# A change to a kernel

A Trainium2 kernel in raw Bass. Each change is traced through the code before it is run; then its result is given, and at the end why.

## The inputs

From the reference program:

~~~python
D_MODEL = 1024
BATCH = 1
SEQ = 1024
DEPTH = 1
GRID_W = 64
NORM_EPS = 1e-6
NEG_INF = -1e30
HY_D = D_MODEL // 4
HY_EMB = 33
HY_BANDS = (HY_EMB - 1) // 2
HY_FFN = 64
HY_MIN_DECAY = math.log(1e-2) / 1.5
HY_MAX_DECAY = math.log(1e-2) / 0.3
RW_N = 64
RW_D = D_MODEL // 2
RW_H = RW_D // RW_N
RW_W_LORA = 64
RW_A_LORA = 64
RW_G_LORA = 128
RW_GN_EPS = 64e-5
NA_HD = 64
NA_D = D_MODEL // 4
NA_H = NA_D // NA_HD
NA_KR = 8
NA_KC = 16
MIX_D = HY_D + RW_D + NA_D
IN_SIZES = (3 * HY_D, 3 * RW_D, RW_G_LORA, 2 * RW_W_LORA, 2 * RW_A_LORA, 3 * NA_D)
IN_D = sum(IN_SIZES)
MOE_GROUPS = 4
MOE_PER_GROUP = 8
MOE_EXPERTS = MOE_GROUPS * MOE_PER_GROUP
MOE_TOPK = 2
MOE_FF = 512
MOE_BLOCK = 256
kernel_name = 'hybrid_hyena_rwkv7_natten_hmoe_encoder'
~~~

The reference program's inputs, by name, type and shape:

~~~text
x: float32 [1, 1024, 1024]
norm1_g: float32 [1, 1024]
w_in: float32 [1, 1024, 3456]
hy_conv_w: float32 [1, 3, 768]
hy_conv_b: float32 [1, 768]
hy_w1: float32 [1, 33, 64]
hy_b1: float32 [1, 64]
hy_w2: float32 [1, 64, 64]
hy_b2: float32 [1, 64]
hy_w3: float32 [1, 64, 64]
hy_b3: float32 [1, 64]
hy_wout: float32 [1, 64, 512]
hy_freq: float32 [1, 64]
hy_skip: float32 [1, 256]
rw_mu: float32 [1, 3, 2, 512]
rw_w0: float32 [1, 2, 512]
rw_w2: float32 [1, 2, 64, 512]
rw_a0: float32 [1, 2, 512]
rw_a2: float32 [1, 2, 64, 512]
rw_kk: float32 [1, 512]
rw_ka: float32 [1, 512]
rw_rk: float32 [1, 8, 64]
rw_g2: float32 [1, 128, 512]
rw_ln_w: float32 [1, 512]
rw_ln_b: float32 [1, 512]
na_rpb: float32 [1, 4, 15, 31]
w_out: float32 [1, 1024, 1024]
norm2_g: float32 [1, 1024]
moe_wg: float32 [1, 1024, 4]
moe_bg: float32 [1, 4]
moe_we: float32 [1, 1024, 32]
moe_be: float32 [1, 32]
moe_w1: float32 [1, 32, 1024, 512]
moe_w3: float32 [1, 32, 1024, 512]
moe_w2: float32 [1, 32, 512, 1024]
norm_f_g: float32 [1024]
~~~

## The kernel

This version passes the check below. Parts that the changes do not touch are left out, as marked.

~~~python
import math
import numpy as np
import concourse.bass as bass
from concourse import mybir
from contextlib import ExitStack, contextmanager
class Memory:
    pass
F32 = mybir.dt.float32
F32R = mybir.dt.float32r
I32 = mybir.dt.int32
U32 = mybir.dt.uint32
ALU = mybir.AluOpType
# ... lines 13 to 15 left out
P = 128
D = 1024
L = 1024
KD = D // P
NT = L // P
HALF = 512
HY_D, RW_D, NA_D = D // 4, D // 2, D // 4
IN_D = 3 * HY_D + 3 * RW_D + 128 + 128 + 128 + 3 * NA_D
CT = IN_D // P
T_HY, T_R, T_K, T_V = 0, 6, 10, 14
T_G, T_W, T_A, T_Q, T_NK, T_NV = 18, 19, 20, 21, 23, 25
EPS = 1e-6
# ... lines 28 to 52 left out
for _p in range(PAIRS):
    ORDER += [T_R + _p, T_K + _p, T_V + _p]
ORDER += [T_HY + _c for _c in range(6)] + [T_Q, T_Q + 1, T_NK, T_NK + 1, T_NV, T_NV + 1]
LATE = 21
def front(nc, A, S, sem):
    ctx = ExitStack()
# ... lines 59 to 76 stand in the diff
        kept_a, kept_v = sem("kept_a"), sem("kept_v")
        late = sb("f_late", [P, 4, L])
        halves = late.rearrange("p t (h c) -> p (t h) c", h=2)
        pos, act = S.proj[0:33, T_R + 3, :], S.proj[0:64, T_K + 3, :]
        arg, turns = S.proj[0:64, T_V + 3, :], S.proj[0:64, T_V + 2, :]
# ... lines 82 to 89 left out
        pm = bank[4:6]
        pf = bank[6:8]
        pn = bank[6]
        fil_in, layer, arg_ready, sine = sem("f_in"), sem("f_layer"), sem("f_arg_ready"), sem("f_sine")
# ... lines 94 to 96 left out
        work = S.proj[:, T_Q:CT, :].rearrange("p t (h c) -> p (t h) c", h=2)
# ... lines 98 to 103 left out
        zw = bank[4:6]
        ssq, kinv, bonus, gated = bank[6][:, 0:8], bank[6], bank[6], bank[7]
        par = S.rpar
        par_in, lora, mid0 = sem("r_par_in"), sem("r_lora_in"), sem("r_mid0")
# ... lines 108 to 117 left out
        span = lambda u: (u // 2, u % 2 * HF)
        pcol = lambda pair, c: par[:, pair, c:c + 1]
        with nc.Block() as block:
            @block.sync
# ... lines 122 to 131 stand in the diff
                    if i == 15:
                        e.wait_ge(f_stored, 32)
                    if LATE <= i < LATE + PAIRS:
                        e.wait_ge(shifted, 6 * (i - LATE) + 6)
                    if i >= LATE + PAIRS:
                        e.wait_ge(w_low, i - PAIRS + 1)
                    if i >= 4:
                        e.wait_ge(w_high, i - 3)
                    e.dma_start(raw(i), A["w_in"][ORDER[i]]).then_inc(w_in[i % 4], 16)
# ... lines 141 to 151 left out
                def others(u):
# ... lines 153 to 155 left out
                    for d in range(2):
                        e.wait_ge(ra_done, 2 * u + d + 1)
                        store(u, d, OP_A, ea2[d], a_out)
                        e.wait_ge(b_done, 2 * u + d + 1)
# ... lines 160 to 173 stand in the diff
                for g in range(2 * CT):
                    if g % 2 == 0 and g // 2 + 3 < CT:
                        load(g // 2 + 3)
                    if g == G0 + 2:
# ... lines 178 to 184 left out
                        others(u - 1)
                for out in (a_out, b_out, r_out, k_out):
                    e.wait_ge(out, 32 * UNITS)
                for out in v_out:
# ... lines 189 to 204 stand in the diff
                        e.wait_ge(w_low, i + 1)
                        if i >= 2:
                            e.wait_ge(kept_a, i - 1)
                            e.wait_ge(kept_v, i - 1)
                    cut = slice(h * HALF, (h + 1) * HALF)
                    for k in range(KD):
                        m = split_matmul(e, pp[j][h][:, :], (wh[j][:, k, :], wl[j][:, k, :]),
                                         (xh[:, k, cut], xl[:, k, cut]), k == 0, k == KD - 1)
                    m.then_inc(p_full, 1)
                def filter_layer(n):
                    if n == 0:
                        e.wait_ge(fil_in, 16 * 7)
                    else:
                        e.wait_ge(sine, n)
                    w, src = (w1, w2, w3)[n], pos if n == 0 else act
                    for h in range(2):
                        m = e.matmul(pm[h][0:64, :], w, src[:, h * HALF:(h + 1) * HALF], start=True, stop=True)
                    m.then_inc(layer, 1)
                def filter_taps(t):
                    if t == 0:
                        e.wait_ge(sine, 3)
                    if t >= 2:
                        e.wait_ge(windowed, t - 1)
                    e.matmul(pf[t % 2][:, :], act[:, t * P:(t + 1) * P], wout, start=True, stop=True).then_inc(f_raw, 1)
# ... lines 229 to 260 left out
                def spread(u):
                    e.wait_ge(kinv_ready, u + 1)
                    for t in range(4):
                        for h in range(2):
                            m = e.matmul(kinv[h * 64:h * 64 + 64, t * P:(t + 1) * P],
                                         small[:, t, h:h + 1].to_broadcast([P, 64]), S.ident[:, :], start=True, stop=True)
                    m.then_inc(kinv_full, 1)
                def bonuses(u):
# ... lines 269 to 281 stand in the diff
                    if s == 0 and 1 <= u <= UNITS:
                        bonuses(u - 1)
                    if 0 <= u < UNITS:
                        if s < 2:
# ... lines 286 to 290 left out
            @block.scalar
            def _(e):
                def high_x(t):
                    e.wait_ge(turned, t + 1)
# ... lines 295 to 314 stand in the diff
                        e.wait_ge(rest_done, UNITS)
# ... lines 316 to 327 stand in the diff
                def middle(u):
                    p, at = span(u)
                    if u == 0:
                        e.wait_ge(mid0, 1)
# ... lines 332 to 336 left out
                    e.activation(rr, S.proj[:, T_R + p, at:at + HF], ACT.Identity, scale=pcol(p, C_MID)).then_inc(mid_r, 1)
                    if u >= 1:
                        e.wait_ge(kk_free, u)
                    e.activation(kk, S.proj[:, T_K + p, at:at + HF], ACT.Identity, scale=pcol(p, C_MID + 1)).then_inc(mid_k, 1)
# ... lines 341 to 343 left out
                    e.activation(vv[u % 2], S.proj[:, T_V + p, at:at + HF], ACT.Identity, scale=pcol(p, C_MID + 2)).then_inc(mid_v, 1)
# ... lines 345 to 351 left out
                def key_squares(u):
# ... lines 353 to 356 left out
                    e.activation(kn, kk, ACT.Square, scale=pcol(p, C_KK)).then_inc(sq_done, 1)
# ... lines 358 to 375 left out
                def key_root(u):
                    e.wait_ge(kmax, u + 1)
                    e.activation(small[:, :, :], small[:, :, :], ACT.Sqrt).then_inc(kroot, 1)
# ... lines 379 to 381 left out
                    e.activation(x2[1], gated[:, :], ACT.Copy).then_inc(gate_done, 1)
                def gate_out(u):
                    p, at = span(u)
# ... lines 385 to 403 stand in the diff
                            e.activation(sq[t % 2], fl[t % 2].rearrange("p d c -> p (d c)"), ACT.Square).then_inc(squared, 1)
                    if g == 12:
                        e.wait_ge(norm_eps, 1)
                        e.activation(S.norm[:, :], S.norm[:, :], ACT.Sqrt).then_inc(norm_root, 1)
# ... lines 408 to 424 left out
                    if g == G0 + 4 * UNITS:
                        gate_out(UNITS - 1)
                        keep(LATE)
                keep(CT - 1)
# ... lines 429 to 438 left out
            def _(e):
                def low_x(t):
                    e.wait_ge(x_high, t + 1)
                    for q in range(2):
                        cut = (slice(None), slice(4 * q, 4 * q + 4), slice(t * P, (t + 1) * P))
# ... lines 444 to 462 stand in the diff
                                    ).then_inc(w_low, 1)
                def keep(i):
                    t = ORDER[i]
# ... lines 466 to 472 stand in the diff
                    for h in range(2):
                        e.tensor_scalar(arg[:, h * HALF:(h + 1) * HALF], pm[h][0:64, :], fb[:, n:n + 1], fb[:, 3:4],
                                        ALU.add, ALU.mult)
                    e.drain()
                    e.tensor_scalar(turns, arg, 1.0 / TWO_PI, ROUND, ALU.mult, ALU.add)
                    e.drain()
                    e.tensor_scalar(turns, turns, -ROUND, None, ALU.add)
                    e.drain()
                    e.scalar_tensor_tensor(out=arg, in0=turns, scalar=-PI2_HI, in1=arg, op0=ALU.mult, op1=ALU.add)
                    e.drain()
                    e.scalar_tensor_tensor(out=arg, in0=turns, scalar=-PI2_LO, in1=arg, op0=ALU.mult, op1=ALU.add)
                    e.drain()
                    e.tensor_scalar(arg, arg, float(np.float32(3.1415925)), -float(np.float32(3.1415925)),
                                    ALU.min, ALU.max).then_inc(arg_ready, 1)
                def filter_taps(t):
                    b = t % 2
                    e.wait_ge(f_raw, t + 1)
                    if t >= 2:
                        e.wait_ge(squared, t - 1)
                    e.tensor_tensor(fl[b][:, :, :], pf[b][:, :].rearrange("p (d c) -> p d c", d=2),
                                    bcast(window[:, t, :], 2), ALU.mult).then_inc(windowed, 1)
                    e.drain()
                    e.tensor_tensor(fsum[:, t, :], fl[b][:, 0, :], fl[b][:, 1, :], ALU.add)
                    e.tensor_tensor(fdif[:, t, :], fl[b][:, 0, :], fl[b][:, 1, :], ALU.subtract).then_inc(combined, 1)
                    e.drain()
                def filter_norm():
# ... lines 499 to 501 left out
                    e.reciprocal(S.norm[:, :], S.norm[:, :])
                    e.drain()
                    e.tensor_scalar(S.norm[:, :], S.norm[:, :], 1.0 / L, None, ALU.mult).then_inc(f_done, 1)
                def parameters():
# ... lines 506 to 513 left out
                    e.sem_inc(mid0, 1)
                def shifts(u):
                    p, at = span(u)
                    e.drain()
                    for o, t, c, ready in ((rr, T_R, MU_R, mid_r), (kk, T_K, MU_K, mid_k), (vv[u % 2], T_V, MU_V, mid_v)):
# ... lines 519 to 521 left out
                        if u % 2 == 0 and t == T_R:
# ... lines 523 to 528 left out
                def outputs(u):
                    p, at = span(u)
                    out = S.proj[:, T_K + p, at:at + HF]
# ... lines 532 to 557 left out
                def keys(u):
# ... lines 559 to 565 left out
                    e.reciprocal(small[:, :, :], small[:, :, :]).then_inc(kinv_ready, 1)
# ... lines 567 to 575 left out
                def products(u):
# ... lines 577 to 581 left out
                    for d in range(2):
                        e.tensor_tensor(a2[d], a2[d], kn, ALU.mult)
                        e.scalar_tensor_tensor(out=ea2[d], in0=kn, scalar=-1.0, in1=ea2[d], op0=ALU.mult, op1=ALU.mult
                                               ).then_inc(ra_done, 1)
                        e.drain()
                        e.tensor_tensor(a2[d], a2[d], en2[d], ALU.mult).then_inc(b_done, 1)
# ... lines 588 to 608 stand in the diff
                    if 0 <= u < UNITS:
                        if s == 0:
                            shifts(u)
                            if u >= 1:
# ... lines 613 to 615 left out
                    if g == G0 + 4 * UNITS:
                        outputs(UNITS - 1)
                        keep(LATE)
                keep(CT - 1)
def hyena(nc, A, S, sem):
    ctx = ExitStack()
    with ctx:
        sb = lambda n, s, t=F32: ctx.enter_context(nc.sbuf_tensor(n, s, t))
        ps = lambda n, s: ctx.enter_context(nc.psum_tensor(n, s, F32))
# ... lines 625 to 634 left out
        with c1:
# ... lines 636 to 640 left out
            with nc.Block() as block:
# ... lines 642 to 649 left out
                def _(e):
                    e.wait_ge(z_ready, 2)
                    for n in range(2 * HY_C):
# ... lines 653 to 655 left out
                        for q in range(4):
                            m = e.transpose(pz[n % 2][:, q, :], zc[:, c, h + 2 * P * q:h + 2 * P * (q + 1) - 1:2], S.ident[:, :])
# ... lines 658 to 699 left out
        py = [ps(f"h_py{j}", [P, HALF]) for j in range(4)]
# ... lines 701 to 813 left out
def attention(nc, A, S, sem):
    ctx = ExitStack()
    with ctx:
        sb = lambda n, s, t=F32: ctx.enter_context(nc.sbuf_tensor(n, s, t))
        ps = lambda n, s: ctx.enter_context(nc.psum_tensor(n, s, F32))
# ... lines 819 to 843 left out
        with nc.Block() as block:
            @block.sync
            def _(e):
                e.dma_start(bias[:, :, :, :], A["na_bias"]).then_inc(par_in, 16)
                e.dma_start(band[:, :], A["na_band"]).then_inc(par_in, 16)
                e.dma_start(S.mix[:, 2:2 + PAIRS, :], S.proj[:, T_K:T_K + PAIRS, :]).then_inc(bonus_in, 16)
                e.wait_ge(bonus_in, 16)
            @block.gpsimd
            def _(e):
# ... lines 853 to 860 left out
                with e.Fori(0, ROWS) as r:
                    for p in range(NPAIR):
                        e.wait_ge(s_full[p], r + 1)
                        q = S.proj[:, T_Q + p, ds(r * HD, HD)]
# ... lines 865 to 868 left out
            def _(e):
                for s in range(0, ROWS - 1):
                    if s >= 2:
                        e.wait_ge(v_kept, s - 1)
                    for p in range(NPAIR):
                        m = e.transpose(t_ps[s % 2][:, p, :], S.proj[:, T_NV + p, s * HD:s * HD + P], S.ident[:, :])
                    m.then_inc(v_turned, 1)
                e.wait_ge(v_kept, ROWS - 1)
                def scores(p, n, s):
                    e.wait_ge(q_ready[p], n + 1)
                    e.matmul(s_ps[p][:, :], qd[p][:, :], S.proj[:, T_NK + p, ds(s * HD, KR * HD)],
                             start=True, stop=True).then_inc(s_full[p], 1)
                def row(r, s, next_s):
                    for p in range(NPAIR):
                        e.wait_ge(exps[p], r + 1)
                        for c in range(4):
                            m = e.transpose(t_ps[p][:, c, :], sc[p][:, c * P:(c + 1) * P], S.ident[:, :])
# ... lines 886 to 896 left out
                    for p in range(NPAIR):
                        e.wait_ge(o_kept[p], r + 1)
                        e.transpose(f_ps[p][:, :], od[p][:, :], S.ident[:, :]).then_inc(f_full[p], 1)
                for p in range(NPAIR):
                    e.sem_inc(s_full[p], 1)
# ... lines 902 to 907 left out
            def _(e):
# ... lines 909 to 922 left out
                def totals(r):
                    e.drain()
                    for p in range(NPAIR):
                        e.wait_ge(exps[p], r + 1)
                        e.reciprocal(inv[:, p:p + 1], tot[:, p:p + 1])
# ... lines 928 to 949 left out
            def _(e):
                with e.Fori(0, ROWS) as r:
                    for p in range(NPAIR):
                        e.wait_ge(top_ready[p], r + 1)
                        e.activation(sc[p][:, :], sc[p][:, :], ACT.Exp, bias=top[:, p:p + 1],
                                     accum_out=tot[:, p:p + 1]).then_inc(exps[p], 1)
# ... lines 956 to 965 left out
def rwkv_scan(nc, A, S, sem):
    ctx = ExitStack()
    with ctx:
        sb = lambda n, s, t=F32: ctx.enter_context(nc.sbuf_tensor(n, s, t))
        ps = lambda n, s: ctx.enter_context(nc.psum_tensor(n, s, F32))
# ... lines 971 to 976 left out
        y = room(T_K, 8).rearrange("p (d n c) -> p d n c", d=2, n=TILES)
# ... lines 978 to 994 left out
        bank = [t.rearrange("p (q c) -> p q c", q=4) for t in (*xb, *thb, *w)]
# ... lines 996 to 999 left out
        gb = [t.rearrange("p (d k c) -> p d k c", d=2, k=2) for t in w[0:2]]
# ... lines 1001 to 1009 left out
        with nc.Block() as block:
# ... lines 1011 to 1019 left out
            def _(e):
                for h in range(2):
                    e.activation(eye[hs[h], :], S.ident[hs[h], hs[h]], ACT.Copy)
# ... lines 1023 to 1036 left out
        g_full, g_kept, turned, tm_kept = sem("s_g_full"), sem("s_g_kept"), sem("s_turned"), sem("s_tm_kept")
# ... lines 1038 to 1048 left out
        with nc.Block() as block:
# ... lines 1050 to 1062 left out
            def _(e):
# ... lines 1064 to 1133 left out
                def products(f, g, back):
# ... lines 1135 to 1141 left out
                    for d in range(2):
                        for k, s in ((0, OP_B), (1, OP_K)):
                            for h, c in quarters:
                                i = mm(gb[h][hs[c], d, k, :], op[j][hs[h], g, d, s, hs[c]],
                                       op[j][hs[h], g, d, OP_R:OP_A + 1, hs[c]], start=True, stop=True)
                    i.then_inc(g_full, 1)
                def turn(f, g, back):
# ... lines 1149 to 1153 left out
                    for d in range(2):
                        for s in range(OP_A, N_OP):
                            for h, c in quarters:
                                i = mm(trb[h][hs[c], d, s - OP_A, :], op[j][hs[h], g, d, s, hs[c]], S.ident[hs[h], hs[h]],
                                       start=True, stop=True)
                    i.then_inc(turned, 1)
# ... lines 1160 to 1227 left out
            def _(e):
# ... lines 1229 to 1243 left out
                def products(f, g):
                    e.wait_ge(g_full, f * 2 + (g + 1))
                    for h in range(2):
                        i = e.tensor_tensor(rec[f % 2][:, g, h, :, S_BR * CH:SLOTS * CH].rearrange("p d (k c) -> p d k c", k=2),
                                            gb[h][:, :, :, :], bcast(mask[:, :, :], 2, 2), ALU.mult)
# ... lines 1249 to 1281 left out
                e.sem_inc(c_kept, 1)
                steps(first, step, last)
            @block.scalar
            def _(e):
# ... lines 1286 to 1296 left out
                def turned_kept(f):
                    j = f % 2
                    for g in range(GP):
                        e.wait_ge(turned, f * 2 + (g + 1))
# ... lines 1301 to 1350 left out
        root_ready, yt_full, y_normed, wo_in = sem("s_root"), sem("s_yt_full"), sem("s_y_normed"), sem("s_wo_in")
        with nc.Block() as block:
# ... lines 1353 to 1364 left out
            def _(e):
# ... lines 1366 to 1374 left out
                def scale(p):
# ... lines 1376 to 1381 left out
                    e.wait_ge(root_ready, p + 1)
                    e.reciprocal(st, st)
                    e.drain()
                    e.tensor_tensor(yy, yy, st.unsqueeze(2).to_broadcast([P, 2 * NT, CH]), ALU.mult).then_inc(y_normed, 1)
                def gate(p):
                    for q in range(2):
# ... lines 1388 to 1390 left out
                        e.tensor_tensor(t, bank[2 * p + q][:, :, :].rearrange("p t c -> p (t c)"),
                                        S.proj[:, T_R + p, cut], ALU.mult)
# ... lines 1393 to 1403 left out
            def _(e):
                for p in range(PAIRS):
                    e.wait_ge(centred, p + 1)
                    e.activation(y[:, 1, p * NT:(p + 1) * NT, :], y[:, 0, p * NT:(p + 1) * NT, :], ACT.Square
                                 ).then_inc(squared, 1)
                    e.wait_ge(eps_ready, p + 1)
                    e.activation(stat[:, p % 2, 1, :], stat[:, p % 2, 1, :], ACT.Sqrt).then_inc(root_ready, 1)
            @block.tensor
            def _(e):
                for p in range(PAIRS):
                    e.wait_ge(y_normed, p + 1)
                    for q in range(2):
                        for t in range(4):
                            m = e.transpose(bank[2 * p + q][:, t, :], y[:, 0, p * NT + 4 * q + t, :], S.ident[:, :])
# ... lines 1418 to 1429 left out
def output_and_router(nc, A, S, sem):
    ctx = ExitStack()
    with ctx:
        sb = lambda n, s, t=F32: ctx.enter_context(nc.sbuf_tensor(n, s, t))
        ps = lambda n, s: ctx.enter_context(nc.psum_tensor(n, s, F32))
# ... lines 1435 to 1437 left out
        gb = sb("o_g", [P, D])
# ... lines 1439 to 1441 left out
        junk = S.proj[:, 14, :]
        at = lambda n, s, t: nc.alloc_sbuf_tensor_at(n, s, F32R, offset=S.proj_at + t * L * 4)
        wh, wl = sb("o_wh", [P, KD, D], F32R), at("o_wl", [P, KD, D], WO_T)
# ... lines 1445 to 1448 left out
        ss, rs = sb("o_ss", [P, 2]), sb("o_rs", [P, 2])
        acc = [[ps(f"o_acc{j}{h}", [P, HALF]) for h in range(2)] for j in range(2)]
        tp = [ps(f"o_tp{j}", [P, 4, P]) for j in range(2)]
        lg = ps("o_lg", [P, NL])
        par_in = sem("o_par_in")
        x_in = [sem(f"o_x_in{j}") for j in range(2)]
        acc_full = sem("o_acc_full")
        x2_ready, squares, mean_ready, root_ready = sem("o_x2"), sem("o_sq"), sem("o_mean"), sem("o_root")
        h2_ready, h2_stored, turned, kept = sem("o_h2"), [sem("o_h2_stored0", True), sem("o_h2_stored1", True)], sem("o_turned"), sem("o_kept")
        lg_full, lg_kept, h2_turned = sem("o_lg_full"), sem("o_lg_kept"), sem("o_h2_turned")
        with nc.Block() as block:
            @block.sync
            def _(e):
                e.dma_start(wr[:, :, :], A["w_router"]).then_inc(par_in, 16)
                e.dma_start(br[:, :], A["b_router"].to_broadcast([P, NL])).then_inc(par_in, 16)
                e.dma_start(gb[:, :], A["norm2_g"].to_broadcast([P, D])).then_inc(par_in, 16)
                for t in range(NT):
                    if t >= 2:
                        e.wait_ge(x2_ready, t - 1)
                    e.dma_start(xin[t % 2], A["x"][t * P:(t + 1) * P, :]).then_inc(x_in[t % 2], 16)
# ... lines 1469 to 1476 left out
            def _(e):
# ... lines 1478 to 1491 left out
                for t in range(NT):
# ... lines 1493 to 1498 left out
                    for k in range(KD):
                        m = e.transpose(tp[k // 4][:, k % 4, :], h2[b][:, k * P:(k + 1) * P], S.ident[:, :])
                    m.then_inc(turned, 1)
                    e.wait_ge(turned, t + 1)
                    e.sem_inc(h2_turned, 1)
# ... lines 1504 to 1512 left out
            def _(e):
                def low(t):
                    e.wait_ge(m_high, t + 1)
                    e.tensor_tensor(ml[t % 2], token_tile(t), mh[t % 2].bitcast(F32), ALU.subtract).then_inc(m_low, 1)
                low(0)
# ... lines 1518 to 1520 left out
                low(1)
                e.wait_ge(par_in, 48)
                for t in range(NT):
                    b = t % 2
                    e.wait_ge(acc_full, t + 1)
                    e.wait_ge(x_in[b], 16 * (t // 2 + 1))
# ... lines 1527 to 1530 left out
                    e.wait_ge(squares, t + 1)
                    e.tensor_scalar(rs[:, b:b + 1], ss[:, b:b + 1], 1.0 / D, EPS, ALU.mult, ALU.add).then_inc(mean_ready, 1)
                    e.wait_ge(root_ready, t + 1)
                    e.reciprocal(rs[:, b:b + 1], rs[:, b:b + 1])
# ... lines 1535 to 1538 left out
                    e.scalar_tensor_tensor(out=h2[b], in0=S.x2[:, t, :], scalar=rs[:, b:b + 1], in1=gb[:, :],
                                           op0=ALU.mult, op1=ALU.mult).then_inc(h2_ready, 1)
                    if t + 2 < NT:
                        low(t + 2)
                    e.wait_ge(turned, t + 1)
                    if t >= 2:
                        e.wait_ge(lg_full, t - 1)
                    e.tensor_copy(h2t[b][:, 0:4, :], tp[0][:, :, :]).then_inc(kept, 1)
# ... lines 1547 to 1549 left out
            def _(e):
                def high(t):
                    e.activation(mh[t % 2], token_tile(t), ACT.Copy).then_inc(m_high, 1)
                high(0)
                for k in range(KD):
                    e.activation(wh[:, k, :], wo[:, k, :], ACT.Copy).then_inc(w_high, 1)
                high(1)
                for t in range(NT):
# ... lines 1558 to 1560 left out
                    e.activation(junk, S.x2[:, t, :], ACT.Square, accum_out=ss[:, b:b + 1]).then_inc(squares, 1)
                    e.wait_ge(mean_ready, t + 1)
                    e.activation(rs[:, b:b + 1], rs[:, b:b + 1], ACT.Sqrt).then_inc(root_ready, 1)
                    if t + 2 < NT:
                        e.wait_ge(m_low, t + 1)
                        high(t + 2)
                    e.wait_ge(turned, t + 1)
                    if t >= 2:
                        e.wait_ge(lg_full, t - 1)
                    e.activation(h2t[b][:, 4:8, :], tp[1][:, :, :], ACT.Copy).then_inc(kept, 1)
def expert_room(S):
    flat = S.proj[:, 8:CT, :].rearrange("p c t -> p (c t)")
# ... lines 1573 to 1581 left out
    of = A[("moe_w1", "moe_w3", "moe_w2")[n]]
    e.dma_start(room[n][j], of[ds(which, 1), :, :, :].rearrange("o p k c -> (o p) k c")).then_inc(done, 16)
def route(nc, A, S, sem, w_in):
    ctx = ExitStack()
    with ctx:
        sb = lambda n, s, t=F32: ctx.enter_context(nc.sbuf_tensor(n, s, t))
        ps = lambda n, s: ctx.enter_context(nc.psum_tensor(n, s, F32))
# ... lines 1589 to 1611 left out
        places, scattered, rows_in, rowf, turned = (sem("q_places"), sem("q_scattered", True), sem("q_rows_in"),
# ... lines 1613 to 1616 left out
        with nc.Block() as block:
# ... lines 1618 to 1641 left out
            def _(e):
# ... lines 1643 to 1649 left out
                e.transpose(pi[:, :], idrowf[:, :], S.ident[0:BLOCKS, 0:BLOCKS]).then_inc(turned, 1)
# ... lines 1651 to 1657 left out
            def _(e):
# ... lines 1659 to 1757 left out
                e.wait_ge(turned, 1)
                e.tensor_copy(S.ids[:, 0:BLOCKS], pi[:, :])
def experts(nc, A, S, sem, w_in):
    ctx = ExitStack()
    with ctx:
        sb = lambda n, s, t=F32: ctx.enter_context(nc.sbuf_tensor(n, s, t))
        ps = lambda n, s: ctx.enter_context(nc.psum_tensor(n, s, F32))
# ... lines 1765 to 1773 left out
        xt = yo[1][:, :].rearrange("p (k c) -> p k c", c=P)
        tp = [ps(f"e_tp{j}", [P, 4, P]) for j in range(2)]
        ph = [ps(f"e_ph{j}", [P, FF]) for j in range(2)]
        pa = ps("e_pa", [P, KF, P])
        py = [ps(f"e_py{j}", [P, HALF]) for j in range(2)]
        idx_ready, x_in, x_used = sem("e_idx_ready"), [sem("e_x_in0", True), sem("e_x_in1", True)], sem("e_x_used")
        turned, x_high, x_low, silu, act_ready = sem("e_turned"), sem("e_x_high"), sem("e_x_low"), sem("e_silu"), sem("e_act_ready")
        a_turned, a_kept, y_kept = sem("e_a_turned"), sem("e_a_kept"), sem("e_y_kept")
        high, low, used, down_done = sem("e_high"), sem("e_low"), sem("e_used"), sem("e_down_done")
# ... lines 1783 to 1797 left out
        with nc.Block() as block:
            @block.sync
            def _(e):
                with e.Fori(1, NP) as i:
                    for j in range(2):
                        n = i * 2 + (j - 2)
                        for k, (done, count) in enumerate(((low, n * PIECES + RING), (low, n * PIECES + PIECES),
                                                           (down_done, n + 1))):
                            e.wait_ge(done, count)
                            e.sem_inc(passed, 1)
                            load_matrix(e, A, room, k, j, i * 2 + j, w_in[j][k])
            @block.gpsimd
            def _(e):
                e.sem_inc(x_used, 2)
                def gather(j, b, n, half_n):
# ... lines 1813 to 1815 left out
                    e.sem_inc(stepped, 1)
                    e.indirect_dma_start(xg[j], None, S.h2d,
                                         bass.IndirectOffsetOnAxis(ap=idx[j][:, :], axis=0)).then_inc(x_in[j], 16)
# ... lines 1819 to 1821 left out
                e.wait_ge(x_in[0], NP * 16)
                e.wait_ge(x_in[1], NP * 16)
            @block.tensor
            def _(e):
                def turn(j, half_n):
                    e.wait_ge(x_in[j], half_n * 16 + 16)
                    for k in range(KD):
                        m = e.transpose(tp[k // 4][:, k % 4, :], xg[j][:, k:D:KD], S.ident[:, :])
                    m.then_inc(turned, 1)
                def up(j, n, s):
                    e.wait_ge(low, n * PIECES + (s + 1))
# ... lines 1833 to 1837 left out
                def expert(j, n, half_n, next_half):
# ... lines 1839 to 1844 left out
                    if next_half is not None:
                        e.wait_ge(x_low, n + 2)
# ... lines 1847 to 1854 left out
                    e.wait_ge(w_in[j][2], half_n * 16 + 16)
# ... lines 1856 to 1863 left out
                e.wait_ge(x_low, 1)
# ... lines 1865 to 1868 left out
            def _(e):
                def split(j, s):
                    e.activation(rh[s % RING][:, :], piece(j, s), ACT.Copy).then_inc(high, 1)
                def rows(j, n):
                    e.wait_ge(turned, n + 1)
                    e.sem_inc(x_used, 1)
# ... lines 1875 to 1877 left out
                def expert(j, n, half_n, next_half):
# ... lines 1879 to 1885 left out
                    def ahead(s):
                        if next_half is not None:
                            if s in (0, 4):
                                e.wait_ge(w_in[1 - j][s // 4], next_half * 16 + 16)
# ... lines 1890 to 1903 left out
                    e.sem_inc(passed, 1)
                    e.dma_start(S.ys[ds(n, 1), :, :].rearrange("o p d -> (o p) d"), yo[j][:, :]).then_inc(stored[j], 16)
                e.sem_inc(stored[0], 16)
                e.sem_inc(stored[1], 16)
                e.sem_inc(y_kept, 2)
                e.wait_ge(w_in[0][0], 16)
# ... lines 1910 to 1912 left out
                e.wait_ge(w_in[0][1], 16)
# ... lines 1914 to 1920 left out
            def _(e):
                def split(j, s, count):
                    e.wait_ge(high, count)
                    e.tensor_tensor(rl[s % RING][:, :], piece(j, s), rh[s % RING][:, :].bitcast(F32), ALU.subtract
                                    ).then_inc(low, 1)
                def rows(j, n):
# ... lines 1927 to 1930 left out
                    m.then_inc(x_low, 1)
                def expert(j, n, half_n, next_half):
# ... lines 1933 to 1946 left out
                    e.tensor_copy(yo[j][:, HALF:D], py[1][:, :]).then_inc(y_kept, 1)
# ... lines 1948 to 1953 left out
        v = [sem(f"f_{n}", n == "x_in") for n in ("idx", "x_in", "w_in", "turned", "kept", "h_full", "silu", "act", "a_turned",
# ... lines 1955 to 1962 left out
        with nc.Block() as block:
            @block.sync
            def _(e):
                def body(b):
                    e.wait_ge(f_st, b * 16 + 16)
                    e.sem_inc(passed, 1)
                    owner = e.value_load(owner_at[0:1, ds(b, 1)], min_val=0, max_val=EXPERTS - 1)
                    load_expert(e, A, room, 0, owner, (f_w, f_w, f_w))
                e.sem_inc(f_st, 16)
                beyond(e, body)
            @block.gpsimd
            def _(e):
                def body(b):
# ... lines 1976 to 1978 left out
                    e.sem_inc(stepped, 1)
# ... lines 1980 to 2007 left out
            def _(e):
                def body(b):
                    e.wait_ge(f_turned, b + 1)
                    e.tensor_copy(xt[:, 0:4, :], tp[0][:, :, :])
                    e.tensor_copy(xt[:, 4:8, :], tp[1][:, :, :]).then_inc(f_kept, 1)
# ... lines 2013 to 2018 left out
                    e.tensor_copy(yo[0][:, HALF:D], py[1][:, :]).then_inc(f_yk, 1)
                beyond(e, body)
            @block.scalar
            def _(e):
                def body(b):
# ... lines 2024 to 2026 left out
                    e.sem_inc(passed, 1)
# ... lines 2028 to 2030 left out
def combine(nc, A, S, sem, out):
    ctx = ExitStack()
    with ctx:
        sb = lambda n, s, t=F32: ctx.enter_context(nc.sbuf_tensor(n, s, t))
        gb = S.proj[:, 8, :]
        NB = 3
        ya = [[S.proj[:, 9 + 2 * j + k, :] for k in range(2)] for j in range(NB)]
        junk = S.proj[:, 16, :]
        ss, rs = sb("z_ss", [P, NT]), sb("z_rs", [P, NT])
        par_in, stored = sem("z_par_in"), sem("z_stored")
        y_in = [sem(f"z_y_in{j}", True) for j in range(NB)]
        summed, squares, mean_ready, root_ready, normed = (sem("z_summed"), sem("z_squares"), sem("z_mean"),
                                                           sem("z_root"), sem("z_normed"))
        with nc.Block() as block:
            @block.sync
            def _(e):
                e.dma_start(gb, A["norm_f_g"].to_broadcast([P, D])).then_inc(par_in, 16)
# ... lines 2048 to 2061 left out
            def _(e):
# ... lines 2063 to 2070 left out
                for t in range(NT):
                    if t + 1 < NT:
                        add(t + 1)
                    e.wait_ge(squares, t + 1)
                    e.tensor_scalar(rs[:, t:t + 1], ss[:, t:t + 1], 1.0 / D, EPS, ALU.mult, ALU.add).then_inc(mean_ready, 1)
                    e.wait_ge(root_ready, t + 1)
# ... lines 2077 to 2081 left out
            def _(e):
                for t in range(NT):
                    e.wait_ge(summed, 2 * t + 2)
                    e.drain()
                    e.activation(junk, S.x2[:, t, :], ACT.Square, accum_out=ss[:, t:t + 1]).then_inc(squares, 1)
                    e.wait_ge(mean_ready, t + 1)
                    e.activation(rs[:, t:t + 1], rs[:, t:t + 1], ACT.Sqrt).then_inc(root_ready, 1)
# ... lines 2089 to 2092 left out
        def sem(name, kept=False):
            s = (whole if kept else ctx).enter_context(nc.semaphore(name))
            if not kept:
                used.append(s)
            return s
# ... lines 2098 to 2103 left out
def program(nc, A, out):
    ctx = ExitStack()
    with ctx:
        sb = lambda n, s, t=F32: ctx.enter_context(nc.sbuf_tensor(n, s, t))
        S = Memory()
        S.proj = sb("proj", [P, CT, L])
        S.proj_at = nc.sbuf_base - CT * L * 4
        S.ident, S.ones = sb("ident", [P, P]), sb("ones", [P, 1])
        S.rpar = sb("rpar", [P, PAIRS, N_PAR])
        S.carry = sb("carry", [P, PAIRS, 2, NCH])
        S.norm = sb("hy_norm", [P, HY_C])
        S.x2 = S.proj[:, 0:NT, :]
        dram = lambda n, s, t=F32: nc.dram_tensor(n, s, t, kind="Internal").ap()
        S.ops = dram("scan_operands", (PAIRS, 2, NT, P, N_OP, P))
        S.filter = dram("hyena_filter", (P, 2, NT, HY_D))
        S.h2d = dram("h2_rows", (L, D))
        S.tok = dram("token_of_place", (BLOCKS * BLK, 1), U32)
        S.ys = dram("expert_rows", (BLOCKS, BLK, D))
        with semaphores(nc, ctx) as sem:
            front(nc, A, S, sem)
        S.logits, S.gate = sb("logits", [P, NT, NL]), sb("gate", [P, NT, 2])
        S.place = sb("place", [P, NT, 2], U32)
        S.ids = sb("ids", [P, BLOCKS + 1], U32)
        S.over = sb("over", [P, OVER + 1], I32)
        S.mix = sb("mix", [P, KD, L])
# ... lines 2129 to 2136 left out
        with semaphores(nc, ctx) as sem:
            w_in = [[sem(f"w{m}_in_{j}") for m in (1, 3, 2)] for j in range(2)]
            route(nc, A, S, sem, w_in)
            experts(nc, A, S, sem, w_in)
# ... lines 2141 to 2217 left out
    I = {name: np.asarray(a) for name, a in inputs.items()}
# ... lines 2219 to 2224 left out
    A = {name[3:]: nc.dram_tensor(name, a.shape, mybir.dt.from_np(a.dtype), kind="ExternalInput").ap()
         for name, a in arrays.items()}
# ... lines 2227 to 2230 left out
~~~

## The check

Each version is built for the chip and then run in the instruction-level simulator with its race detector on. The run must end, and the outputs must be finite and agree with the reference within bounds. A version can fail by a data race, a semaphore race, a deadlock, NaN or inf, wrong values, a read of memory that it has not written, or a refusal by the build. The simulator fills memory that was never written with NaN and refuses most reads of bytes that still belong to an earlier tile.

## Change 1, to the kernel above

~~~diff
--- before.py
+++ after.py
@@ -59,18 +59,21 @@
     with ctx:
         sb = lambda n, s, t=F32: ctx.enter_context(nc.sbuf_tensor(n, s, t))
         ps = lambda n, s: ctx.enter_context(nc.psum_tensor(n, s, F32))
-        xt = [S.proj[:, CT - 1 - j, :] for j in range(2)]
-        junk, gb = S.proj[:, CT - 3, :], S.proj[:, CT - 4, :]
-        ss, rs = sb("a_ss", [P, 2]), sb("a_rs", [P, 2])
+        xt = [S.proj[:, t, :] for t in (T_R + 1, T_R + 2, T_K + 1, T_K + 2, T_V + 1, T_Q, T_Q + 1, T_NK)]
+        junk, gb = S.proj[:, T_NK + 1, :], S.proj[:, T_NV, :]
+        ss, rs = sb("a_ss", [P, NT]), sb("a_rs", [P, NT])
         xh, xl = sb("a_xh", [P, KD, L], F32R), sb("a_xl", [P, KD, L], F32R)
         wh, wl = ([sb(f"a_{n}{j}", [P, KD, P], F32R) for j in range(2)] for n in ("wh", "wl"))
         raw_at = lambda i: ORDER[i] if i < LATE else T_V + (i - LATE) % PAIRS
         raw = lambda i: S.proj[:, raw_at(i), :].rearrange("p (k c) -> p k c", c=P)
         bank = [ps(f"a_b{j}", [P, HALF]) for j in range(8)]
         pp = [bank[0:2], bank[2:4]]
-        tp = [[bank[b].rearrange("p (q c) -> p q c", q=4) for b in two] for two in ((6, 7), (0, 1))]
-        x_in, w_in = [sem(f"x_in{j}") for j in range(2)], [sem(f"w_in{j}") for j in range(4)]
-        g_in, x_free = sem("g_in"), sem("x_free")
+        tp = [[bank[b].rearrange("p (q c) -> p q c", q=4) for b in two] for two in ((6, 7), (4, 5))]
+        half_tiles = [(0, 0), (1, 0), (0, 1), (1, 1)] + [(i, h) for i in range(2, CT) for h in range(2)]
+        full = lambda i, h: half_tiles.index((i, h)) + 1
+        both = lambda i: max(full(i, 0), full(i, 1))
+        x_in, w_in = [sem(f"x_in{j}") for j in range(NT)], [sem(f"w_in{j}") for j in range(4)]
+        g_in = sem("g_in")
         squares, mean_ready, root_ready = sem("squares"), sem("mean_ready"), sem("root_ready")
         x_normed, turned, x_high, x_low = sem("x_normed"), sem("turned"), sem("x_high"), sem("x_low")
         w_high, w_low, p_full = sem("w_high"), sem("w_low"), sem("p_full")
@@ -122,10 +125,6 @@
             def _(e):
                 e.dma_start(S.ident[:, :], A["ident"]).then_inc(g_in, 16)
                 e.dma_start(gb, A["norm1_g"].to_broadcast([P, D])).then_inc(g_in, 16)
-                for t in range(NT):
-                    if t >= 2:
-                        e.wait_ge(x_free, t - 1)
-                    e.dma_start(xt[t % 2], A["x"][t * P:(t + 1) * P, :]).then_inc(x_in[t % 2], 16)
                 def load(i):
                     if i == 11:
                         e.wait_ge(f_done, 1)
@@ -160,14 +159,16 @@
                         store(u, d, OP_B, a2[d], b_out)
                         e.wait_ge(k_done, 2 * u + d + 1)
                         store(u, d, OP_K, en2[d], k_out)
-                load(0)
-                load(1)
+                for t in range(NT):
+                    e.dma_start(xt[t], A["x"][t * P:(t + 1) * P, :]).then_inc(x_in[t], 16)
+                    if t in (2, 4):
+                        load(t // 2 - 1)
                 for to, of in ((pos, "hy_pos"), (w1, "hy_w1"), (w2, "hy_w2"), (w3, "hy_w3"), (fb, "hy_fb"), (wout, "hy_wout")):
                     e.dma_start(to, A[of]).then_inc(fil_in, 16)
                 e.dma_start(window, A["hy_decay"].rearrange("(t p) c -> p t c", p=P)).then_inc(fil_in, 16)
                 load(2)
                 e.dma_start(par[:, :, 0:C_MID], A["rw_par"]).then_inc(par_in, 16)
-                e.wait_ge(x_normed, NT)
+                e.wait_ge(turned, NT)
                 e.dma_start(reset, A["rw_reset"][:, 0:HF]).then_inc(par_in, 16)
                 e.dma_start(heads[:, :], A["rw_heads"]).then_inc(par_in, 16)
                 e.dma_start(lw[:, :, :], A["rw_lora"][0]).then_inc(lora, 16)
@@ -189,16 +190,13 @@
                     e.wait_ge(out, 16 * UNITS)
             @block.tensor
             def _(e):
-                for t in range(NT):
+                def turn_x(t):
                     e.wait_ge(x_normed, t + 1)
                     if t >= 2:
                         e.wait_ge(x_low, t - 1)
                     for k in range(KD):
-                        m = e.transpose(tp[t % 2][k // 4][:, k % 4, :], xt[t % 2][:, k * P:(k + 1) * P], S.ident[:, :])
+                        m = e.transpose(tp[t % 2][k // 4][:, k % 4, :], xt[t][:, k * P:(k + 1) * P], S.ident[:, :])
                     m.then_inc(turned, 1)
-                    e.wait_ge(turned, t + 1)
-                    e.sem_inc(x_free, 1)
-                e.wait_ge(x_low, NT)
                 def half_tile(i, h):
                     j = i % 2
                     if h == 0:
@@ -269,13 +267,23 @@
                     e.wait_ge(kk_free, u + 1)
                     e.wait_ge(pb_done, u + 1)
                     e.matmul(bonus[:, :], heads[:, :], x2[0], start=True, stop=True).then_inc(bon_full, 1)
+                for t in range(5):
+                    turn_x(t)
+                e.wait_ge(x_low, 4)
                 for g in range(2 * CT):
-                    half_tile(g // 2, g % 2)
-                    if g in (1, 3, 5):
-                        filter_layer(g // 2)
-                    if g in (7, 8, 9, 10):
-                        filter_taps(2 * (g - 7))
-                        filter_taps(2 * (g - 7) + 1)
+                    if g == 2:
+                        e.wait_ge(x_low, NT)
+                    half_tile(*half_tiles[g])
+                    if g == 0:
+                        turn_x(5)
+                        turn_x(6)
+                    if g == 1:
+                        turn_x(7)
+                    if g in (2, 4, 6):
+                        filter_layer(g // 2 - 1)
+                    if g in (8, 9, 10, 11):
+                        filter_taps(2 * (g - 8))
+                        filter_taps(2 * (g - 8) + 1)
                     if g == 12:
                         filter_norm()
                     u, s = divmod(g + 1 - G0, 4)
@@ -295,20 +303,17 @@
                     for q in range(2):
                         m = e.activation(xh[:, 4 * q:4 * q + 4, t * P:(t + 1) * P], tp[t % 2][q], ACT.Copy)
                     m.then_inc(x_high, 1)
-                for t in range(NT):
-                    e.wait_ge(x_in[t % 2], 16 * (t // 2 + 1))
+                def square_x(t):
+                    e.wait_ge(x_in[t], 16)
                     if t >= 1:
                         e.drain()
-                    e.activation(junk, xt[t % 2], ACT.Square, accum_out=ss[:, t % 2:t % 2 + 1]).then_inc(squares, 1)
+                    e.activation(junk, xt[t], ACT.Square, accum_out=ss[:, t:t + 1]).then_inc(squares, 1)
                     e.wait_ge(mean_ready, t + 1)
-                    e.activation(rs[:, t % 2:t % 2 + 1], rs[:, t % 2:t % 2 + 1], ACT.Sqrt).then_inc(root_ready, 1)
-                    if t >= 1:
-                        high_x(t - 1)
-                high_x(NT - 1)
+                    e.activation(rs[:, t:t + 1], rs[:, t:t + 1], ACT.Sqrt).then_inc(root_ready, 1)
                 def high(i):
                     e.wait_ge(w_in[i % 4], 16 * (i // 4 + 1))
                     if i >= 2:
-                        e.wait_ge(p_full, 2 * i - 2)
+                        e.wait_ge(p_full, both(i - 2))
                     e.activation(wh[i % 2][:, :, :], raw(i), ACT.Copy).then_inc(w_high, 1)
                 def keep(i):
                     if i == LATE:
@@ -316,12 +321,12 @@
                     t = ORDER[i]
                     if t in (T_W, T_G):
                         for h in range(2):
-                            e.wait_ge(p_full, 2 * i + 1 + h)
+                            e.wait_ge(p_full, full(i, h))
                             m = e.activation(S.proj[:, t, h * HALF:(h + 1) * HALF], pp[i % 2][h][:, :],
                                              ACT.Tanh if t == T_W else ACT.Sigmoid)
                         m.then_inc(kept_a, 1)
                     else:
-                        e.wait_ge(p_full, 2 * i + 1)
+                        e.wait_ge(p_full, full(i, 0))
                         if i < LATE:
                             e.wait_ge(w_low, i + 1)
                         e.activation(S.proj[:, t, 0:HALF], pp[i % 2][0][:, :], ACT.Copy).then_inc(kept_a, 1)
@@ -385,19 +390,25 @@
                     if u + 1 < UNITS:
                         e.wait_ge(shifted, 3 * u + 4)
                     e.activation(S.proj[:, T_R + p, at:at + HF], gated[:, :], ACT.Copy, scale=pcol(p, C_LNW)).then_inc(gate_free, 1)
-                high(0)
-                for g in range(2 * CT):
+                for t in range(NT):
+                    square_x(t)
+                    if t >= 1:
+                        high_x(t - 1)
+                    if t in (4, 6):
+                        high(t // 2 - 2)
+                high_x(NT - 1)
+                for g in range(2, 2 * CT):
                     i = g // 2
                     if g % 2 == 0:
-                        if i >= 1 and i - 1 != LATE:
+                        if i - 1 != LATE:
                             keep(i - 1)
                         if i + 1 < CT:
                             high(i + 1)
-                    if g in (1, 3, 5):
-                        e.wait_ge(arg_ready, g // 2 + 1)
+                    if g in (2, 4, 6):
+                        e.wait_ge(arg_ready, g // 2)
                         e.activation(act, arg, ACT.Sin).then_inc(sine, 1)
-                    if g in (7, 8, 9, 10):
-                        for t in (2 * (g - 7), 2 * (g - 7) + 1):
+                    if g in (8, 9, 10, 11):
+                        for t in (2 * (g - 8), 2 * (g - 8) + 1):
                             e.wait_ge(windowed, t + 1)
                             if t >= 2:
                                 e.wait_ge(f_summed, t)
@@ -444,19 +455,15 @@
                         m = e.tensor_tensor(xl[cut], tp[t % 2][q], xh[cut].bitcast(F32), ALU.subtract)
                     m.then_inc(x_low, 1)
                 e.wait_ge(g_in, 32)
-                for t in range(NT):
-                    b = t % 2
+                def norm_x(t):
+                    r = rs[:, t:t + 1]
                     e.wait_ge(squares, t + 1)
-                    e.tensor_scalar(rs[:, b:b + 1], ss[:, b:b + 1], 1.0 / D, EPS, ALU.mult, ALU.add
-                                    ).then_inc(mean_ready, 1)
+                    e.tensor_scalar(r, ss[:, t:t + 1], 1.0 / D, EPS, ALU.mult, ALU.add).then_inc(mean_ready, 1)
                     e.wait_ge(root_ready, t + 1)
-                    e.reciprocal(rs[:, b:b + 1], rs[:, b:b + 1])
-                    e.drain()
-                    e.scalar_tensor_tensor(out=xt[b], in0=xt[b], scalar=rs[:, b:b + 1],
-                                           in1=gb, op0=ALU.mult, op1=ALU.mult).then_inc(x_normed, 1)
-                    if t >= 1:
-                        low_x(t - 1)
-                low_x(NT - 1)
+                    e.reciprocal(r, r)
+                    e.drain()
+                    e.scalar_tensor_tensor(out=xt[t], in0=xt[t], scalar=r, in1=gb, op0=ALU.mult, op1=ALU.mult
+                                           ).then_inc(x_normed, 1)
                 def low(i):
                     e.wait_ge(w_high, i + 1)
                     e.tensor_tensor(wl[i % 2][:, :, :], raw(i), wh[i % 2][:, :, :].bitcast(F32), ALU.subtract
@@ -466,7 +473,7 @@
                     if t in (T_W, T_G):
                         e.sem_inc(kept_v, 1)
                     else:
-                        e.wait_ge(p_full, 2 * i + 2)
+                        e.wait_ge(p_full, full(i, 1))
                         e.tensor_copy(S.proj[:, t, HALF:L], pp[i % 2][1][:, :]).then_inc(kept_v, 1)
                 def filter_layer(n):
                     e.wait_ge(layer, n + 1)
@@ -588,21 +595,27 @@
                         e.drain()
                         e.tensor_tensor(en2[d], en2[d], kd2[d], ALU.mult).then_inc(k_done, 1)
                     e.sem_inc(unit_done, 1)
-                low(0)
-                for g in range(2 * CT):
+                for t in range(NT):
+                    norm_x(t)
+                    if t >= 1:
+                        low_x(t - 1)
+                    if t in (4, 6):
+                        low(t // 2 - 2)
+                low_x(NT - 1)
+                for g in range(2, 2 * CT):
                     i = g // 2
                     if g % 2 == 0:
-                        if i >= 1 and i - 1 != LATE:
+                        if i - 1 != LATE:
                             keep(i - 1)
                         if i + 1 < CT:
                             low(i + 1)
-                    if g in (1, 3, 5):
-                        filter_layer(g // 2)
+                    if g in (2, 4, 6):
+                        filter_layer(g // 2 - 1)
                     if g == 6:
                         parameters()
-                    if g in (7, 8, 9, 10):
-                        filter_taps(2 * (g - 7))
-                        filter_taps(2 * (g - 7) + 1)
+                    if g in (8, 9, 10, 11):
+                        filter_taps(2 * (g - 8))
+                        filter_taps(2 * (g - 8) + 1)
                     if g == 12:
                         filter_norm()
                     u, s = divmod(g - G0, 4)
~~~

### Trace

1. Hunks in order.
   - Setup: `xt` becomes eight `S.proj` tiles, `gb` moves, `ss`/`rs` grow to `[P, NT]`, `tp[1]` moves from banks 0,1 to 4,5. `half_tiles`, `full` and `both` are new, `x_in` has eight semaphores, and `x_free` goes.
   - Sync: the x loads move below the helpers and interleave with `load(0)`, `load(1)`. `x_normed` becomes `turned` in the wait before `reset`.
   - Tensor: `turn_x` is interleaved with the first half tiles, and filter layers and taps shift by one g.
   - Scalar and vector: preambles are interleaved with `high`/`low` of tiles 0 and 1, loops start at g=2, and `p_full` counts go through `full`/`both`.

2. Tile numbers. `xt` = 7, 8, 11, 12, 15, 21, 22, 23; `junk` = 24; `gb` = 25. These ten are distinct. The printed filter areas are `pos` 9, `act` 13, `arg` 17, `turns` 16, so none meets an x tile. CT is 27. The printed ORDER pieces hold 12 + 12 entries, so three come first, and T_W, T_A, T_G (18 to 20) are the only tiles not otherwise listed. Loads 0, 1 and 2 therefore land in 18 to 20, clear of x.

3. Could `window`, the small weights, `fl` or `sq` sit on an x tile? Lines 82 to 89 are left out. One bound is printed: only `load(11)` waits on `f_done`, and loads 6 to 10 fill tiles 7, 11, 15, 8, 12 without it. That makes long-lived filter data in those five tiles unlikely. Tiles 21 to 23 cannot be bounded this way; this stays an unseen point.

4. When are x tiles overwritten? `load(6)` into tile 7 is issued at sync g=6, after `e.wait_ge(turned, NT)`. The eighth `turned` follows all transposes, each after `x_normed`, itself after `squares`. So the square, the normalisation and the transpose of every x tile are finished, as are the uses of `junk` and `gb`. The DMAs of `reset`, `heads` and `lw` have the same cover, and the stronger wait is needed now that x lives inside `work`. It is present.

5. Removed waits. `x_free` guarded reuse of two x slots; eight slots have no reuse. Each `x_in[t]` gets a single 16, and `e.wait_ge(x_in[t], 16)` matches. The removed `x_low` NT wait before the loop becomes 4 before g=0 and NT at g=2.

6. First half tiles. (0,0) and (1,0) read columns 0:512, which are x tiles 0 to 3. `x_low >= 4` covers `xl`, and `low_x` waited on `x_high`, so `xh` is covered too. (0,1) and (1,1) read 512:1024, at g=2 and 3, after `x_low >= 8`.

7. PSUM. g=0 writes bank 0 and g=1 writes bank 2, while transposes 5 to 7 use banks 4,5 / 6,7 / 4,5. With `tp[1]` on banks 0,1 this would clash; the move prevents it. `turn_x(5)` waits `x_low >= 4`, so tile 3's readers of banks 4,5 are done. `turn_x(6)` waits 5 and `turn_x(7)` waits 6, likewise. `filter_layer(0)` writes banks 4,5 at g=2 after all eight `x_low`. Taps write 6,7 at g=8, later still.

8. Does the preamble deadlock?
   - Scalar: sq0, then sq1/high_x0, up to sq4/high_x3/high(0), sq5/high_x4, sq6/high_x5/high(1), sq7/high_x6, high_x7. Vector mirrors it with norm/low_x and low(0), low(1).
   - `turn_x(4)` needs x_normed 5 (vector t=4) and x_low 3 (t=3). x_low 4 then comes at vector t=4, and w_low 1 after it.
   - `high_x(4)` needs turned 5, which precedes half tile (0,0).
   - `turn_x(5)` needs norm5, which precedes low_x4. `turn_x(6)` needs norm6 and x_low 5; low_x4 needs x_high 5, available. `high_x(5)` needs turned 6, issued before `turn_x(6)`.
   - (1,0) needs w_low 2 from vector t=6, which needs high(1), after turned 6. `turn_x(7)` needs norm7 and x_low 6, both reachable. `high_x(7)` needs turned 8. No cycle.
   - Sync issues load(0) and load(1) before its `turned` wait.

9. Counts. `full`: (0,0)=1, (1,0)=2, (0,1)=3, (1,1)=4, then 2i+1+h. `high(2)` rewrites `wh[0]`, last read by (0,1): `both(0)`=3, correct. `high(3)`: `both(1)`=4. For i=4, `both(2)`=6, the old 2i-2. Vector `keep` uses `full(i,1)`, except for T_W and T_G. `low(2)` rewrites `wl[0]` after `w_high` 3, itself after p_full 3.

10. Main loop from g=2. Tensor does (0,1) then filter layer 0. Scalar does keep(0) with counts 1 and 3, high(2), then `arg_ready` 1; vector does keep(0), low(2), layer 1. At g=4, (2,0) waits w_low 3 and kept 1, both given at g=2; layer 1 waits sine 1 from scalar g=2. At g=8, (4,0) wants w_low 5 and kept 3, both from g=6, and taps want sine 3, also from g=6. keep(3) at g=8 wants p_full 8 from g=7. At the last trip g=53, `half_tiles[53]` is (26,1), and the final `keep(26)` waits 53 and 54. Consistent.

11. Shifted taps end at g=11, with `filter_norm` still at g=12 on three engines. `kept` for V0 (i=5) comes at g=12. The value of G0 is left out. Banks 4,5 (`zw`) were free from filter use since layer 2, and its reader precedes sine 3, so a start at g=11 would not meet them.

12. `ss`/`rs` columns. Vector writes `rs[:, t]`, scalar roots it after `mean_ready`, vector inverts after `root_ready`, drains, then uses it as pointer scalar. That drain matters, since the Trainium skill says a Vector read-after-write needs more than queue order. `junk` rewrites keep their `e.drain()`. `norm_x` reads `gb` after `g_in` 32. Growth is 48 bytes per partition and five semaphores net.

13. Weighing: deadlock, PSUM and counts close on printed lines. The riskiest new access is x living in tiles 21 to 23 and among the projection tiles; `e.wait_ge(turned, NT)` closes it against later loads, and only hidden filter placements remain open. The expected result is a pass.

Verdict before the run: it passes the check (chance of passing: 86 in 100).

### Result

The version passed the check. It also gave the right result on a Trainium2 chip.

## Why change 1 passed

A near version failed with a data race:

~~~text
RaceCondition: Single-core race (core 0)
READ(proj) without proper synchronization with prior op WRITE(proj) that updates r_par_in to 32, but this READ only waited on r_par_in >= 0. The prior op is SDMA packets on HWDGE queue of SP (qSPDynamicHW) engines 0,1,2,3,4,5,6,7,8,9,10,11,12,13,14,15 (#21 on engine 0).
Prior Instruction I-74 :  SP DMACopy wait:S[x_normed]>=8 out=[dt.float32@proj_set+24064:[[27648, 128], [1, 512]]] in=[dt.float32@in_rw_reset_set:[[1024, 128], [1, 512]]] queue=qSPDynamicHW mode=Copy oob_is_err=True cce_op=AluOpType.bypass single_packet=False ant_dge_precooked=True  update:S[r_par_in]+=16
[cut]
~~~

From that version to this one:

~~~diff
--- before.py
+++ after.py
@@ -169,5 +169,5 @@
                 load(2)
                 e.dma_start(par[:, :, 0:C_MID], A["rw_par"]).then_inc(par_in, 16)
-                e.wait_ge(x_normed, NT)
+                e.wait_ge(turned, NT)
                 e.dma_start(reset, A["rw_reset"][:, 0:HF]).then_inc(par_in, 16)
                 e.dma_start(heads[:, :], A["rw_heads"]).then_inc(par_in, 16)
~~~

The riskiest place is the `reset` DMA. The message gives its target as `proj_set+24064`, and 24064 = 23 × 1024 + 512: the second half of tile 23, columns 512 to 1023. After the change tile 23 (`T_NK`) is `xt[7]`, the last x tile.

The transposes in `turn_x(7)` read it on TensorE after `e.wait_ge(x_normed, t + 1)`. A wait for `x_normed` 8 on the sync queue therefore starts the DMA as soon as those transposes may start, with nothing ordering the two. The near version did that and raced. The message cuts off the reader; it is likely one of these transposes.

`e.wait_ge(turned, NT)` needs eight increments, each attached to the last transpose of a tile. The Trainium skill says matmuls complete in program order and engine-attached updates fire on completion, so at 8 every read of `xt[7]` is over. That rule, with the code, decides the case.

Before the change tile 23 held `gb`, last read by the vector instruction that raised `x_normed` to 8, so the old wait sufficed for these bytes.

The trace in hindsight. Step 4 decided it: `turned` follows every transpose. One reason there is false: "the stronger wait is needed now that x lives inside `work`". `work` is tiles 21 to 26, and the old x slots, tiles 26 and 25, lay inside it too. What is new is that the half tile `reset` writes, in tile 23, holds `xt[7]` instead of `gb`. The recounted numbers of the other steps hold. Steps 3 and 11 rested on left-out lines (filter placements, `G0`). The simulator pass settles, for the simulator, the doubt about filter data on tiles 21 to 23; the chip run gave the right result.

To carry over. When a buffer moves into space that a later DMA overwrites, list its readers on every engine and check that the DMA waits for the last of them; a semaphore that only lets that reader start does not cover it.
